# A change to a kernel

A Trainium2 kernel in raw Bass. Each change is traced through the code before it is run; then its result is given, and at the end why.

## The inputs

From the reference program:

~~~python
D_MODEL = 1024
BATCH = 1
SEQ = 1024
DEPTH = 1
DEC_BATCH = 8
DEC_SEQ = 8
PAST_LEN = 4096
PAGE_SIZE = 128
HEAD_DIM = 64
MIX_WIDTH = D_MODEL
RWKV_WIDTH = MIX_WIDTH // 2
ATTN_WIDTH = MIX_WIDTH - RWKV_WIDTH
RWKV_HEADS = RWKV_WIDTH // HEAD_DIM
ATTN_HEADS = ATTN_WIDTH // HEAD_DIM
DECAY_LORA = 32
AAA_LORA = 32
GATE_LORA = 96
RWKV_PROJ = 3 * RWKV_WIDTH + DECAY_LORA + AAA_LORA + GATE_LORA
IN_PROJ = RWKV_PROJ + 3 * ATTN_WIDTH
DILATED = ((128, 1), (512, 4), (2048, 16))
WIN_MAX = 2048
ROPE_THETA = 10000.0
N_GROUPS = 4
EXPERTS_PER_GROUP = 8
N_EXPERTS = N_GROUPS * EXPERTS_PER_GROUP
TOP_K_INNER = 2
EXPERT_FF = 256
PLE_DIM = 256
RMS_EPS = 1e-6
LNX_EPS = 1e-5 * HEAD_DIM
NEG_INF = -1e30
kernel_name = 'hymba_rwkv7_dilated_hmoe_step'
~~~

The reference program's inputs, by name, type and shape:

~~~text
x_prompt: float32 [1, 1024, 1024]
x_sample: float32 [8, 8, 1024]
cache_k_win: float32 [1, 8, 2048, 8, 64]
cache_v_win: float32 [1, 8, 2048, 8, 64]
state_wkv: float32 [1, 8, 8, 64, 64]
state_shift: float32 [1, 8, 1696]
p_prompt: float32 [1, 1, 1024, 256]
p_sample: float32 [1, 8, 8, 256]
norm_mix: float32 [1, 1024]
w_in: float32 [1, 1024, 3232]
mu_shift: float32 [1, 1696]
decay_w0: float32 [1, 512]
decay_w2: float32 [1, 32, 512]
iclr_a0: float32 [1, 512]
iclr_a2: float32 [1, 32, 512]
gate_g2: float32 [1, 96, 512]
k_k: float32 [1, 512]
k_a: float32 [1, 512]
r_k: float32 [1, 8, 64]
lnx_w: float32 [1, 512]
lnx_b: float32 [1, 512]
attn_out_norm: float32 [1, 512]
w_out: float32 [1, 1024, 1024]
norm_ffn: float32 [1, 1024]
router_group_w: float32 [1, 1024, 4]
router_group_b: float32 [1, 4]
router_expert_w: float32 [1, 1024, 32]
router_expert_b: float32 [1, 32]
expert_w_gate: float32 [1, 32, 1024, 256]
expert_w_up: float32 [1, 32, 1024, 256]
expert_w_down: float32 [1, 32, 256, 1024]
norm_ple: float32 [1, 1024]
ple_gate_w: float32 [1, 1024, 1024]
ple_proj: float32 [1, 256, 1024]
norm_final: float32 [1024]
~~~

## The kernel

This version passes the check below. Parts that the changes do not touch are left out, as marked.

~~~python
import numpy as np
import concourse.bass as bass
from concourse import mybir
from contextlib import ExitStack
D = 1024
KD = D // 128
S = 1024
NB, NT = 8, 8
TS = NB * NT
T = S + TS
CW = 64
NC = S // CW
NCH = NC + 1
H, E = 8, 64
RW = H * E
J = H // 2
LORA = 160
RP = 3 * RW + LORA
IP = RP + 3 * RW
TT = 9
CHUNKS = [(0, 352), (352, 352), (704, 384)]
# ... lines 22 to 52 left out
def raw_out(act, bank, n, raw, rows=128):
# ... lines 54 to 60 left out
def inputs(nc, g):
    with ExitStack() as ctx:
        sb = lambda n, s: ctx.enter_context(nc.sbuf_tensor(n, s, f32))
        sem = g.sems["inputs"].__getitem__
        bank = g.bank
# ... lines 66 to 70 left out
        edge, ends = g.edges[:, 3 * J:3 * J + 2, :], g.ends[:, 3 * J:3 * J + 2, :]
        rows = (128, 32)
        x_in = [sem(f"x{i}") for i in range(6)]
        squared, summed, meaned, rooted, normed, w_in, done, evac, tail, tail_evac, first, mixed, mixed_b, params = (
            sem(n) for n in NAMES["inputs"][6:])
        with nc.Block() as block:
# ... lines 77 to 100 left out
            def _(act):
                def squares(n, ks):
# ... lines 103 to 218 left out
def rwkv(nc, g):
    with ExitStack() as ctx:
        sb = lambda n, s: ctx.enter_context(nc.sbuf_tensor(n, s, f32))
# ... lines 222 to 238 left out
        st, w0t = sb("st", [128, 2, E]), sb("w0t", [128, E])
# ... lines 240 to 243 left out
        bank = g.bank
# ... lines 245 to 250 left out
        sn = flat(wt[:, :, :])[:, 0:NB * E].rearrange("p (b e) -> p b e", b=NB)
        yT, cen, squares = kk, flat(xb[:, :, :]), tmp
# ... lines 253 to 262 left out
        PER = {"z": 10, "x": 10, "t": 8}
# ... lines 264 to 266 left out
        turned_piece = lambda n: (SUBS[n][0], min(SUBS[n][1], NC - SUBS[n][0]))
# ... lines 268 to 275 left out
        at = {z: x for x, z in enumerate(SLOTS)}
        hs = lambda hh: slice(64 * hh, 64 * hh + 64)
        qs = lambda hh, c: hs(hh if c % 2 == 0 else 1 - hh)
# ... lines 279 to 284 stand in the diff
        def jobs(j):
# ... lines 286 to 304 left out
        s = g.sems["rwkv"] | g.sems["early"]
# ... lines 306 to 311 left out
        with nc.Block() as block:
            @block.sync
            def _(sp):
# ... lines 315 to 329 left out
                load_wg(0)
# ... lines 331 to 348 stand in the diff
                        next_w3("r", jn)
# ... lines 350 to 352 left out
                    if jn == J - 1:
                        for q in "rkv":
                            sp.wait_ge(s[q + "_mm"], 3 * J)
# ... lines 356 to 365 stand in the diff
            @block.tensor
            def _(pe):
# ... lines 368 to 372 left out
                def spread(of, out, part):
                    for tt in range(4 * part, min(4 * part + 4, TT)):
                        n = rows_of(tt)
                        for h in range(2):
                            mm = pe.matmul(out[E * h:E * h + E, 128 * (tt % 4):128 * (tt % 4) + n],
# ... lines 378 to 385 left out
                def job(j, q, n, rows=range(KD)):
# ... lines 387 to 391 left out
                    if rows[0] == 0 and i >= 3:
                        qb, nb, pb = todo[i - 3]
                        if pb is None:
                            pe.wait_ge(s["t_ev"], nb + 1)
                        else:
                            pe.wait_ge(s[qb + "_ev"], 3 * pb + nb + 1)
                    elif rows[0] == 0 and j == J:
                        pe.wait_ge(s["t_ev"], 6)
# ... lines 400 to 410 left out
                def attention_part(h):
# ... lines 412 to 416 left out
                    if h == 0:
                        pe.wait_ge(g.qkv_in, 16)
                        pe.wait_ge(s["b_xev"], PER["x"] * J)
                        pe.wait_ge(s["b_tev"], PER["t"] * J)
                    if kd == 0 and at_ >= 3:
                        qb, nb, pb = todo[at_ - 3]
                        if pb is None:
                            pe.wait_ge(s["t_ev"], 3 * (qb == "h") + nb + 1)
# ... lines 425 to 427 left out
                    if kd == KD - 1:
                        mm.then_inc(s["t_mm"], 1)
                def slot(j, x):
# ... lines 431 to 470 left out
                    elif z[0] == "bonus":
                        a, w = CHUNKS[z[1]]
                        pe.wait_ge(s["a_rkr"], j + 1)
                        mm = pe.matmul(out[:, 0:w], g.headones[:, :], tmp[:, a:a + w], start=True, stop=True)
                    elif z[0] == "gm":
                        pe.wait_ge(s["a_bk"], j + 1)
# ... lines 477 to 485 left out
                    elif z[0] == "v":
                        pe.wait_ge(s["a_v"], j + 1)
# ... lines 488 to 515 left out
                def between(j):
                    jn, jp = after(j), before(j)
                    ahead, behind = jn is not None, jp is not None
# ... lines 519 to 526 left out
                    if 0 <= j < J:
                        pe.wait_ge(s["b_xev"], PER["x"] * (j + 1))
                        pe.wait_ge(s["b_tev"], PER["t"] * (j + 1))
                        pe.wait_ge(s["v_ev"], 3 * j + 3)
                    if ahead and j <= 0:
# ... lines 532 to 534 left out
                    for n in range(3):
                        if ahead and n:
# ... lines 537 to 549 stand in the diff
                        group(3 + n)
                        if behind and n == 3:
                            pe.wait_ge(s["d_sq"], 3 * jp + 3)
                            head_sums(squares, bank[3]).then_inc(s["d_var"], 1)
                    if behind:
                        pe.wait_ge(s["d_rec"], jp + 1)
                        for part in range(3):
                            spread(stat, bank[NORM_SPREAD[part]], part).then_inc(s["d_bc"], 1)
                    for n in range(6):
                        if ahead:
                            job(j, "r", n // 2, halves[n % 2])
                        if behind and n == 1:
# ... lines 562 to 564 left out
                        if ahead and n == 1:
                            pe.wait_ge(s["a_sq"], jn + 1)
                            if behind:
                                pe.wait_ge(s["d_bcx"], 3 * jp + 1)
                            head_sums(tmp, bank[7]).then_inc(s["a_ss"], 1)
                        if ahead and n == 3:
                            pe.wait_ge(s["a_rec"], jn + 1)
                            if behind:
                                pe.wait_ge(s["d_bcx"], 3 * jp + 3)
                            for part in range(3):
                                spread(kstat, bank[KEY_SPREAD[part]], part).then_inc(s["a_nb"], 1)
# ... lines 576 to 580 left out
                def products_am(j):
                    pe.wait_ge(s["a_k"], j + 1)
# ... lines 583 to 595 left out
                def inverse_part(j, h):
# ... lines 597 to 600 left out
                    elif kind == "z":
                        pe.wait_ge(s["b_tev"], PER["t"] * j + 2 * (lv - 1) + sub + 1)
                    elif kind == "x":
                        if lv == 0:
                            pe.wait_ge(s["b_initx"], 2 * j + sub + 1)
                        pe.wait_ge(s["b_zev"], PER["z"] * j + 2 * lv + sub + 1)
                    else:
                        pe.wait_ge(s["b_xev"], PER["x"] * j + 2 * lv + sub + 1)
# ... lines 609 to 624 left out
                def step_u(j, c):
# ... lines 626 to 628 left out
                    if c < NC:
                        pe.wait_ge(s["c_sev"], (NC + 1) * j + c + 1)
# ... lines 631 to 635 left out
                    mm.then_inc(s["c_u"], 1)
# ... lines 637 to 639 left out
                    if c == 8:
                        pe.wait_ge(s["c_yev"], 2 * j + 1)
                    if c == NC:
                        pe.wait_ge(s["c_sev"], (NC + 1) * (j + 1))
                    for hh in range(2):
                        if c < NC:
                            pe.matmul(yout(c, hh), st[hs(hh), c % 2, :], query[hs(hh), c, :], start=True, stop=False)
                        else:
                            pe.matmul(yout(c, hh), g.ident[hs(hh), hs(hh)], w0s[hs(hh), 1, :, :], start=True, stop=False)
                def step_state(j, c):
                    pe.wait_ge(s["c_uev"], NCH * j + c + 1)
                    pe.wait_ge(s["c_uev1"], NCH * j + c + 1)
                    if c < NC:
                        for hh in range(2):
                            mm = pe.matmul(bank[2][hs(hh), SC], bkt[:, c, hh, :], uv[:, c, hh, :], start=False, stop=True)
                        mm.then_inc(s["c_s"], 1)
# ... lines 656 to 661 stand in the diff
                    def parts(n):
                        for h in todo[:n]:
# ... lines 664 to 675 left out
                    pe.wait_ge(s["a_query"], jp + 1)
# ... lines 677 to 679 left out
                    for c in range(NCH):
                        step_u(jp, c)
                        parts(1)
                        if j < J - 1 and c == 14:
                            pe.wait_ge(s["b_xev"], PER["x"] * (j + 1))
                            pe.wait_ge(s["b_tev"], PER["t"] * (j + 1))
# ... lines 686 to 698 left out
                        if j == J and c < 7:
                            attention_part(3 * KD + 2 * c + 1)
# ... lines 701 to 706 stand in the diff
                        mm = pe.matmul(bank[3][hs(hh), :], bkt[:, NC, hh, :], uvm[:, hh, :, :], start=True, stop=True)
                    mm.then_inc(s["c_s"], 1)
                pe.wait_ge(s["ready"], 1)
# ... lines 710 to 714 left out
            def _(act):
                def shift_out(j, q, n, b):
                    a, w = CHUNKS[n]
# ... lines 718 to 726 left out
                def attention_out(m):
                    i, n = m // 3, m % 3
                    a, w = CHUNKS[n]
                    act.wait_ge(s["t_mm"], m + 1)
                    act.activation((g.qr, g.kr)[i][:, a:a + w], bank[job_bank(J - 1, "qh"[i], n)][:, 0:w], ACT.Copy).then_inc(s["t_ev"], 1)
                def between(j):
                    jn, jp = after(j), before(j)
                    ahead, behind, own = jn is not None, jp is not None, 0 <= j < J
# ... lines 735 to 742 left out
                    def side(z):
# ... lines 744 to 746 left out
                        if z[0] == "start":
                            end = act.activation(w0s[:, :, :, :].rearrange("p a b t -> p b a t"),
                                                 b[:, 0:128].rearrange("p (b a t) -> p b a t", b=NB, a=2), ACT.Copy)
                        elif z[0] == "turn":
                            end = act.activation(w0t[:, :], b[:, 0:E], ACT.Copy)
                        elif z[0] in ("bk", "v"):
                            c0, c1 = 4 * z[1], min(4 * z[1] + 4, NCH)
                            if z[0] == "bk":
                                end = act.activation(bkt[:, c0:c1, :, :].rearrange("p c h e -> p (c h e)"), b[:, 0:128 * (c1 - c0)], ACT.Copy)
                            else:
                                for i in range(min(2, c1 - c0)):
                                    to = uv[64:128, c0 + i:c1:2, :, :].rearrange("p c h e -> p c (h e)")
                                    end = act.activation(to, b[64 * i:64 * i + 64, 0:128 * to.shape[1]].rearrange("p (c x) -> p c x", x=128), ACT.Copy)
# ... lines 760 to 766 stand in the diff
                        act.wait_ge(s["a_ar1"], j + 1)
                        act.activation(query[:, :, :], ar[:, :, 1, :], ACT.Copy).then_inc(s["a_query"], 1)
                    if ahead:
# ... lines 770 to 772 left out
                    if ahead and jn:
                        act.wait_ge(s["a_v"], jn)
                        act.wait_ge(s["a_rkr"], jn)
                        out("k", 0)
                    if ahead:
# ... lines 778 to 781 left out
                    if j == J - 1:
                        act.wait_ge(s["a_rkr"], J)
# ... lines 784 to 794 stand in the diff
                    if ahead and not jn:
# ... lines 796 to 798 left out
                    if ahead:
                        act.wait_ge(s["a_cum"], jn + 1)
                        act.activation(gain_before[:, :], cumb[:, :], ACT.Exp, scale=-LOGC)
                        out("k", 1)
                    if behind:
                        act.wait_ge(s["d_eps"], jp + 1)
                        act.activation(stat[:, :], stat[:, :], ACT.Sqrt).then_inc(s["d_root"], 1)
# ... lines 806 to 808 left out
                    if ahead:
# ... lines 810 to 812 left out
                        act.activation(gain[:, :], cum[:, :], ACT.Exp, scale=-LOGC).then_inc(s["a_exp"], 1)
                        act.wait_ge(s["a_kk"], jn + 1)
                        act.activation(tmp[:, :], kk[:, :], ACT.Square).then_inc(s["a_sq"], 1)
# ... lines 816 to 822 left out
                    if ahead:
                        act.wait_ge(s["a_max"], jn + 1)
                        act.activation(kstat[:, :], kstat[:, :], ACT.Sqrt).then_inc(s["a_root"], 1)
# ... lines 826 to 877 left out
            def _(dve):
# ... lines 879 to 890 left out
                        dve.tensor_copy(g.ends[:, J * KIND[q] + j, :], raw[:, S::NT + 1]).then_inc(s["ends"], 1)
# ... lines 892 to 902 left out
                    dve.tensor_tensor(cumb[:, :], cum[:, :], lw[:, :], ALU.subtract).then_inc(s["a_cum"], 1)
# ... lines 904 to 914 left out
                def between(j):
                    jn, jp = after(j), before(j)
                    ahead, behind, own = jn is not None, jp is not None, 0 <= j < J
# ... lines 918 to 960 left out
                        dve.tensor_scalar(stat[0:64, 16:18], bank[3][0:64, 16:18], 1.0 / E, LNX_EPS, ALU.mult, ALU.add).then_inc(s["d_eps"], 1)
# ... lines 962 to 971 left out
                    if behind:
                        for n, (a, w) in enumerate(SPANS):
                            dve.wait_ge(s["d_bc"], 3 * jp + n + 1)
                            dve.scalar_tensor_tensor(out=cen[:, a:a + w], in0=cen[:, a:a + w], scalar=param("lnx_w", jp),
                                                     in1=bank[NORM_SPREAD[n]][:, 0:w], op0=ALU.mult, op1=ALU.mult).then_inc(s["d_bcx"], 1)
# ... lines 977 to 980 left out
                    if behind:
                        dve.drain()
                        for n, (a, w) in enumerate(CHUNKS):
                            dve.wait_ge(s["g_mm"], 3 * jp + n + 1)
                            dve.tensor_tensor(cen[:, a:a + w], cen[:, a:a + w], bank[job_bank(j, "g", n)][:, 0:w], ALU.mult).then_inc(s["g_ev"], 1)
                    if ahead:
                        dve.wait_ge(s["a_ss"], jn + 1)
                        dve.tensor_scalar(kstat[:, 0:16], bank[7][:, 0:16], 1e-24, None, ALU.max)
                        dve.tensor_scalar(kstat[0:64, 16:18], bank[7][0:64, 16:18], 1e-24, None, ALU.max).then_inc(s["a_max"], 1)
# ... lines 990 to 992 left out
                    if ahead:
                        dve.wait_ge(s["a_root"], jn + 1)
                        dve.reciprocal(kstat[:, :], kstat[:, :]).then_inc(s["a_rec"], 1)
                    if own:
                        pairs(3)
                    if ahead:
                        for n, (a, w) in enumerate(SPANS):
                            dve.wait_ge(s["a_nb"], 3 * jn + n + 1)
                            dve.tensor_tensor(kk[:, a:a + w], kk[:, a:a + w], bank[KEY_SPREAD[n]][:, 0:w], ALU.mult).then_inc(s["a_nbx"], 1)
# ... lines 1002 to 1010 left out
                    if ahead:
                        if own:
                            wait_made(dve, j, at[("v", 4)])
                            dve.wait_ge(s["a_query"], j + 1)
                        dve.drain()
                        dve.wait_ge(s["a_exp"], jn + 1)
                        dve.scalar_tensor_tensor(out=ar[:, :, 0, :], in0=c3(kk[:, :]), scalar=-1.0, in1=c3(gain_before[:, :]), op0=ALU.mult, op1=ALU.mult)
                        dve.tensor_tensor(bk[:, :, 0, :], c3(tmp[:, :]), c3(gain_inv[:, :]), ALU.mult).then_inc(s["a_k"], 1)
                        dve.tensor_tensor(bk[:, :, 1, :], c3(k[:, :]), c3(gain_inv[:, :]), ALU.mult).then_inc(s["a_bk"], 1)
# ... lines 1020 to 1022 left out
                        dve.tensor_tensor(ar[:, :, 1, :], c3(r[:, :]), c3(gain[:, :]), ALU.mult).then_inc(s["a_ar1"], 1)
                        dve.scalar_tensor_tensor(out=tmp[:, :], in0=r[:, :], scalar=param("r_k", jn), in1=k[:, :], op0=ALU.mult, op1=ALU.mult).then_inc(s["a_rkr"], 1)
                        shift_in(jn, "v", 0)
                        shift_in(jn, "v", 1)
                def first_parts(j):
                    cs = lambda sub: slice(8 * sub, 8 * sub + 8)
                    x = xa[j % 2]
                    for sub in range(2):
# ... lines 1031 to 1033 left out
                        dve.tensor_tensor(x[:, cs(sub), :], b3(bank[MB[sub]], 8), br(g.m_level[:, 0, :], 8), ALU.mult)
                        dve.tensor_tensor(alow[:, cs(sub), :], b3(bank[EB[sub]], 8), br(g.m_low[:, 0, :], 8), ALU.mult)
# ... lines 1036 to 1042 stand in the diff
                    for sub in range(2):
                        dve.tensor_tensor(xb[:, cs(sub), :], xb[:, cs(sub), :], br(g.m_eye[:, :], 8), ALU.add).then_inc(s["b_initx"], 1)
                def inverse_out(j, h):
                    sub, lv, kind = h % 2, level(h), kind_of(h)
                    ev, od = b3(bank[EB[sub]], 4), b3(bank[OB[sub]], 4)
                    dve.wait_ge(s["b_" + kind], PER[kind] * j + 2 * lv + sub + 1)
# ... lines 1049 to 1060 left out
                def inverse_and_steps(j):
                    jp = before(j)
                    todo = list(range(PARTS)) if j < J else []
                    def parts(n):
                        for h in todo[:n]:
                            inverse_out(j, h)
# ... lines 1067 to 1073 stand in the diff
                        shift_in(j, "v", 2).then_inc(s["a_v"], 1)
                    if jp is None:
                        parts(PARTS)
                        return
                    for c in range(NCH):
                        dve.wait_ge(s["c_u"], NCH * jp + c + 1)
                        dve.tensor_copy(uv[0:64, c, 1, :], bank[1][0:64, 0:E]).then_inc(s["c_uev1"], 1)
                        parts(1)
                        if c < NC:
                            dve.wait_ge(s["c_s"], (NC + 1) * jp + c + 1)
                            dve.tensor_scalar(st[:, (c + 1) % 2, :], bank[2][:, SC], chunk_gain[:, jp % 2, c:c + 1], None, ALU.mult).then_inc(s["c_sev"], 1)
                        parts(1)
                    dve.drain()
                    dve.wait_ge(s["c_uev"], NCH * (jp + 1))
                    dve.wait_ge(s["c_y"], NCH * (jp + 1))
# ... lines 1089 to 1091 left out
                    last.then_inc(s["c_um"], 1)
                    dve.wait_ge(s["c_s"], (NC + 1) * (jp + 1))
                    dve.tensor_tensor(sn[:, :, :], bank[3][:, :].rearrange("p (b e) -> p b e", b=NB), s0[jp % 2][:, :, :], ALU.add)
                    dve.drain()
                    dve.tensor_tensor(sn[:, :, :], sn[:, :, :], seq_gain[:, jp % 2, :].unsqueeze(2).broadcast_to([128, NB, E]), ALU.mult).then_inc(s["d_in"], 1)
# ... lines 1097 to 1101 left out
                dve.memset(raw_r[:, 0:1], 0.0).then_inc(s["ready"], 1)
# ... lines 1103 to 1107 left out
SCALE = E ** -0.5
NSEL = 1280
KB = NSEL // 128
def attention(nc, g):
# ... lines 1112 to 1119 stand in the diff
        qr, kr = g.qr[:, 0:T], g.kr
        vt = sb("vt", [128, TT, 128])
# ... lines 1122 to 1133 left out
        s = g.sems["attention"]
# ... lines 1135 to 1137 left out
        TURNS = [(0, 4), (4, 4), (8, 3)]
# ... lines 1139 to 1152 left out
        for x, z in enumerate(slots):
# ... lines 1154 to 1158 left out
        def wait_slot_read(pe, j, x):
            pe.wait_ge(free[x % 2], uses(x % 2) * j + x // 2 + 1)
# ... lines 1161 to 1168 stand in the diff
                for j in range(J):
                    sp.wait_ge(s["q_done"], 2 * j + 2)
                    sp.dma_start(g.o_kT[128 * j:128 * j + 128, :], kr[:, :]).then_inc(s["q_outs"], 16)
                    sp.wait_ge(s["v_ev"], 3 * j + 3)
                    sp.dma_start(g.o_v[0:S, :].rearrange("(t p) c -> p t c", p=128)[:, :, 128 * j:128 * j + 128], vt[:, 0:8, :]).then_inc(s["q_outs"], 16)
                    sp.dma_start(g.o_v[S:T, 128 * j:128 * j + 128], vt[0:64, 8, :]).then_inc(s["q_outs"], 16)
                    sp.wait_ge(s["d_scored"], j + 1)
                    sp.dma_start(g.cache[:, :], g.d_vcj[j]).then_inc(s["vc_in"], 16)
                    if j + 1 < J:
                        sp.wait_ge(s["v_mm"], 3 * j + 3)
                        sp.dma_start(w3[:, :, :, :], g.d_wqkv[j + 1]).then_inc(s["q_w"], 16)
# ... lines 1180 to 1196 stand in the diff
                pool.drain()
                pool.memset(qd[:, :, :, :], 0.0).then_inc(s["zeroed"], 1)
                g.clear(pool, "feed_forward")
            @block.tensor
            def _(pe):
                def project(j):
                    if j:
                        pe.wait_ge(s["q_w"], 16 * j)
                    else:
                        pe.wait_ge(g.qkv_in, 16)
                    for i in range(2 if j else 0):
                        for n, (a, w) in enumerate(CHUNKS):
                            if i and n:
                                pe.wait_ge(free[n - 1], uses(n - 1) * j)
                            for k in range(KD):
# ... lines 1212 to 1218 stand in the diff
                                if j:
                                    pe.wait_ge(s["q_ev"], 6 * (j - 1) + 3 * n + c + 1)
                                pe.matmul(bank[QK[n][c]][:, 0:w], rot[:, :], (qr, kr)[n][:, a:a + w], start=True, stop=True).then_inc(s["q_rot"], 1)
# ... lines 1222 to 1401 left out
            def _(dve):
# ... lines 1403 to 1463 left out
                def decode_pick(j):
# ... lines 1465 to 1467 left out
                    dve.wait_ge(s["d_valued"], j + 1)
# ... lines 1469 to 1479 stand in the diff
                    for i in range(8):
# ... lines 1481 to 1500 left out
G, EPG, NE, FF = 4, 8, 32, 256
# ... lines 1502 to 1506 left out
NW, NX = 4, 3
# ... lines 1508 to 1510 left out
TURNS = [(e,) for e in range(SINGLES - 4 * len(PAIRED))]
# ... lines 1512 to 1514 left out
IN_TURN = [e for places in TURNS for e in places]
load_of = {e: n for n, e in enumerate(IN_TURN)}
turn_of = lambda e: next(u for u, places in enumerate(TURNS) if e in places)
# ... lines 1518 to 1520 left out
WSIZE = 2 * KD * FF + 2 * D
def rows_of(t):
    return min(128, T - 128 * t)
def split_weights(x):
    gate, up, down = x[:, 0:KD * FF], x[:, KD * FF:2 * KD * FF], x[:, 2 * KD * FF:WSIZE]
# ... lines 1526 to 1539 left out
def feed_forward(nc, g):
    with ExitStack() as ctx:
        sb = lambda n, s, d=f32: ctx.enter_context(nc.sbuf_tensor(n, s, d))
        bank = g.bank
# ... lines 1544 to 1584 left out
        s = g.sems["feed_forward"]
        kept, w_in, wd_in, xg_in = ([s[f"{n}{i}"] for i in range(m)] for n, m in (("kept", 3), ("w", NW), ("wd", NW), ("x", NX)))
        LOADS = ((gain, g.d_ffn_gain), (wr, g.d_wr), (br, g.d_br), (upper, g.d_upper), (iota, g.d_iota),
                 (w4, g.d_w4), (w32, g.d_w32), (fixed, g.d_fixed), (i32t, g.d_i32t), (valid, g.d_valid), (tokv, g.d_tokv), (pad_a, g.d_pad_a))
        with nc.Block() as block:
            @block.sync
            def _(sp):
                for dst, src in LOADS:
                    if dst is i32t:
                        sp.wait_ge(s["summed"], 1)
                    sp.dma_start(dst, src).then_inc(s["consts"], 16)
# ... lines 1596 to 1598 left out
                for t in range(TT):
                    sp.wait_ge(s["xnorm"], t + 1)
                    sp.dma_start(g.xn[128 * t:128 * t + 128, :], xn[:, t % 3, :]).then_inc(kept[t % 3], 16)
# ... lines 1602 to 1608 left out
                for u in range(turn_of(IN_TURN[NE - NW - 1]) + 2):
                    for m in (load_of[e] + NW for e in TURNS[u]):
                        if m < NE:
                            which = sp.value_load(order[0:1, IN_TURN[m]:IN_TURN[m] + 1], min_val=0, max_val=NE - 1)
                            sp.wait_ge(s["up"], u + 1)
                            load_chosen_up(sp, g, weights[m % NW], which, w_in[m % NW])
                    for m in (load_of[e] + NW for e in TURNS[u - 1] if u):
                        if m < NE:
# ... lines 1617 to 1624 stand in the diff
                pool.memset(g.h[64:128, TT - 1, :], 0.0).then_inc(s["zeroed"], 1)
                for i in range(3):
                    pool.wait_ge(kept[i], 16 * len(range(i, TT, 3)))
                pool.wait_ge(s["idx"], 1)
                for u, places in enumerate(TURNS):
                    if u == next(n for n, places in enumerate(TURNS) if max(places) >= NW):
# ... lines 1631 to 1633 left out
                    for i, e in enumerate(places):
# ... lines 1635 to 1638 left out
            def _(pe):
                def project(t):
                    r = rows_of(t)
                    for part, rows in ((0, g.rwT), (1, g.attT)):
# ... lines 1643 to 1651 left out
                        for i in range(2):
                            if t:
                                pe.wait_ge(s["evicted"], 4 * (t - 1) + 2 * part + i + 1)
                            for k in range(J):
                                if t == 0 and i == 0:
                                    if part == 0:
                                        if k == 0:
                                            pe.wait_ge(g.rw_in, 32)
                                        pe.wait_ge(g.wo_in[k], 16)
                                    else:
                                        pe.wait_ge(s["gained"], k + 1)
                                mm = pe.matmul(bank[2 * part + i][:, :], rows[:, k, 128 * t:128 * t + 128], wo[:, J * part + k, 512 * i:512 * i + 512],
                                               start=(k == 0), stop=(k == J - 1))
# ... lines 1665 to 1714 left out
                def up(u):
# ... lines 1716 to 1739 left out
                def down(u):
# ... lines 1741 to 2056 left out
def later_passes(nc, g):
    with ExitStack() as ctx:
        sb = lambda n, s, d=f32: ctx.enter_context(nc.sbuf_tensor(n, s, d))
        bank = g.bank
# ... lines 2061 to 2183 left out
def finish(nc, g):
    with ExitStack() as ctx:
        sb = lambda n, s: ctx.enter_context(nc.sbuf_tensor(n, s, f32))
        sem = g.sems["finish"].__getitem__
        bank = g.bank
# ... lines 2189 to 2318 left out
CACHE_POSITIONS = [x for x in range(1536) if x % 16 < 8] + list(range(1536, 2048))
def masks():
# ... lines 2321 to 2336 left out
    rot = np.zeros((128, 128))
# ... lines 2338 to 2342 left out
    count = log_count(np.arange(128)[:, None] + (S - 128) - np.arange(S)[None, :])
    r = np.arange(128)
    mcache = log_count(2048 + (r % NT)[:, None] - np.array(CACHE_POSITIONS)[None, :])
    token = NT * (r // 16) + r % NT
    own = np.arange(TS)[None, :]
    mnew = np.where(token[:, None] // NT == own // NT, log_count(token[:, None] % NT - own % NT), -8e30)
# ... lines 2349 to 2356 left out
    return dict(routing, mcache=f(mcache), mnew=f(mnew), own_tok=f(token[:, None] == own), own_half=f(own_half), cos=f(np.cos(ang)), sin=f(np.sin(ang)), rot=f(rot), count=f(count), m_low=f(low), m_level=f(level), m_pair=f(pair), m_seq=f(mseq), m_eye=f(two(s == t)),
                keep=f(np.broadcast_to(keep, (128, T))), ones=f(np.ones((128, 128))), headones=f(p // E == q // E), ident=f(p == q),
                center=f((p == q) - (p // E == q // E) / E), headsel=f(p // E == np.arange(2)[None, :]))
def lay_out(i):
# ... lines 2361 to 2383 left out
    return dict(masks(), kcj=kcj, wqkv=wqkv, wrkv=wrkv, x=x, wout=c(a["w_out"][0]), ffn_gain=over(a["norm_ffn"][0]), final_gain=over(a["norm_final"]),
# ... lines 2385 to 2388 left out
                edges=c(edges), stT=c(a["state_wkv"][0].transpose(1, 3, 0, 2).reshape(RW, NB * E)))
OUTS = dict(ends=(128, 3 * J + 2, 1 + NB), pwkv=(RW, E), swkv=(RW, NB * E), kT=(RW, T), v=(T, RW), y=(T, D))
NAMES = dict(
# ... lines 2392 to 2402 stand in the diff
    feed_forward="summed meaned rooted gained projected evicted added zeroed squared f_meaned f_rooted consts xnorm turned evac logits lev "
                 "p_in shifted exped counted ranked placed found idx ordered p_done p_out "
                 "x_turned xev up silu gated h_turned h down yev stored0 stored1 kept0 kept1 kept2 w0 w1 w2 w3 wd0 wd1 wd2 wd3 x0 x1 x2",
    later_passes="tok_in zero_in scat idx_in x_in turned xev up silu h down yev stored w0 w1 rows combined y0 y1",
    finish="gain_in combined squared meaned rooted normed turned evac gates sigd updated y_squared y_meaned y_rooted y_ready outs y0 y1 y2 y3")
NAMES = {stage: names.split() for stage, names in NAMES.items()}
class Parts:
    def __init__(self):
        self.sems, self.held = {}, {}
    def take(self, nc, stage):
        self.held[stage] = ExitStack()
        self.sems[stage] = {n: self.held[stage].enter_context(nc.semaphore(f"{stage}_{n}")) for n in NAMES[stage]}
# ... lines 2415 to 2417 left out
    def clear(self, pool, *stages):
        for stage in stages:
            for semaphore in self.sems[stage].values():
                pool.sem_clear(semaphore)
def build(nc, g):
    with ExitStack() as ctx:
        sb = lambda n, s, d=f32: ctx.enter_context(nc.sbuf_tensor(n, s, d))
        g.bank = [ctx.enter_context(nc.psum_tensor(f"bank{i}", [128, 512], f32)) for i in range(8)]
        for stage in ("early", "kept", "inputs", "rwkv"):
# ... lines 2427 to 2432 stand in the diff
            def _(pool):
# ... lines 2434 to 2437 left out
        g.xn = nc.dram_tensor("xn_rows", (TT * 128, D), f32, kind="Internal").ap()
        g.rw = nc.dram_tensor("rw_rows", (RW, T), f32, kind="Internal").ap()
        g.yb = nc.dram_tensor("y_rows", (sum(CAPS), D), f32, kind="Internal").ap()
        g.yb2 = nc.dram_tensor("y_rows_later", (NE * CAP, D), f32, kind="Internal").ap()
        g.h = sb("h", [128, TT, D])
        g.ss = sb("ss", [128, TT])
        with ExitStack() as mix:
            sm = lambda n, s, d=f32: mix.enter_context(nc.sbuf_tensor(n, s, d))
# ... lines 2446 to 2451 stand in the diff
                g.constants = [(g.ident[:, :], g.d_ident)]
                g.headones, g.center, g.headsel = se("headones", [128, 128]), se("center", [128, 128]), se("headsel", [128, 2])
                g.m_low, g.m_level, g.m_pair = se("m_low", [128, 2, CW]), se("m_level", [128, 7, CW]), se("m_pair", [128, 2, 128])
                g.m_seq, g.m_eye, g.keep = se("m_seq", [128, NB]), se("m_eye", [128, CW]), se("keep", [128, T])
                g.constants += [(g.headones[:, :], g.d_headones), (g.center[:, :], g.d_center), (g.headsel[:, :], g.d_headsel), (g.m_low[:, :, :], g.d_m_low), (g.m_level[:, :, :], g.d_m_level),
                                (g.m_pair[:, :, :], g.d_m_pair), (g.m_seq[:, :], g.d_m_seq), (g.m_eye[:, :], g.d_m_eye), (g.keep[:, :], g.d_keep)]
                g.ends, g.edges = se("ends", [128, 3 * J + 2, 1 + NB]), se("edges", [128, 3 * J + 2, NB])
# ... lines 2459 to 2487 left out
def kernel(**inputs):
# ... lines 2489 to 2499 left out
    ends = np.asarray(r["out_ends"]).transpose(1, 0, 2).reshape(-1, 1 + NB)[:RP]
# ... lines 2501 to 2508 left out
~~~

## The check

Each version is built for the chip and then run in the instruction-level simulator with its race detector on. The run must end, and the outputs must be finite and agree with the reference within bounds. A version can fail by a data race, a semaphore race, a deadlock, NaN or inf, wrong values, a read of memory that it has not written, or a refusal by the build. The simulator fills memory that was never written with NaN and refuses most reads of bytes that still belong to an earlier tile.

## Change 1, to the kernel above

~~~diff
--- before.py
+++ after.py
@@ -279,6 +279,7 @@
         both = lambda x: x.rearrange("p a t -> p (a t)")
         SC = slice(448, 512)
         CENTER, NORM_SPREAD, KEY_SPREAD = (7, 2, 3), (7, 2, 3), (2, 3, 7)
+        center_bank = lambda j, n: bank[(7, 1, 0)[n] if j == J - 1 else CENTER[n]]
         param = lambda name, j: g.prm[:, PC[name] + j:PC[name] + j + 1]
         before = lambda j: j - 1 if j >= 1 else None
         after = lambda j: j + 1 if j + 1 < J else None
@@ -331,18 +332,26 @@
                 load_wg(1)
                 for j in range(-1, J + 1):
                     jn, jp = after(j), before(j)
+                    if j == J:
+                        sp.wait_ge(s["a_rkr"], J)
+                        sp.wait_ge(s["b_xev"], PER["x"] * J)
+                        sp.wait_ge(s["b_tev"], PER["t"] * J)
+                        sp.dma_start(g.cos, g.d_cos).then_inc(g.turn_in, 16)
+                        sp.dma_start(g.sin, g.d_sin).then_inc(g.turn_in, 16)
+                        sp.wait_ge(s["c_sev"], (NC + 1) * (J - 1) + NB + 4)
+                        sp.dma_start(g.rot, g.d_rot).then_inc(g.turn_in, 16)
                     if jp is not None:
                         sp.wait_ge(s["c_sev"], (NC + 1) * (jp + 1))
-                        sp.dma_start(g.o_pwkv[128 * jp:128 * jp + 128, :], st[:, NC % 2, :]).then_inc(s["c_outs"], 16)
+                        sp.dma_start(g.o_pwkv[128 * jp:128 * jp + 128, :], st[:, NC % 2, :]).then_inc(g.c_outs, 16)
                         sp.wait_ge(s["d_in"], jp + 1)
-                        sp.dma_start(g.o_swkv[128 * jp:128 * jp + 128, :], sn[:, :, :].rearrange("p b v -> p (b v)")).then_inc(s["c_outs"], 16)
+                        sp.dma_start(g.o_swkv[128 * jp:128 * jp + 128, :], sn[:, :, :].rearrange("p b v -> p (b v)")).then_inc(g.c_outs, 16)
                         if jp + 2 < J:
                             load_s0(jp + 2)
                     if jn is not None:
                         next_w3("k", jn)
                     if jp is not None:
                         sp.wait_ge(s["g_ev"], 3 * jp + 3)
-                        sp.dma_start(g.rw[128 * jp:128 * jp + 128, :], cen).then_inc(s["rw_out"], 16)
+                        sp.dma_start(g.rw[128 * jp:128 * jp + 128, :], cen).then_inc(g.rw_out, 16)
                         if jp + 2 < J:
                             load_wg(jp + 2)
                     if jn is not None:
@@ -356,10 +365,7 @@
                         sp.dma_start(g.w3[:, :], g.d_wqkv[0].rearrange("p k i c -> p (k i c)")).then_inc(g.qkv_in, 16)
                     if jn == J - 1:
                         sp.wait_ge(s["ends"], 3 * J)
-                        sp.dma_start(g.o_ends, g.ends[:, :, :]).then_inc(s["out_ends"], 16)
-                sp.wait_ge(s["out_ends"], 16)
-                sp.wait_ge(s["c_outs"], 32 * J)
-                sp.wait_ge(s["rw_out"], 16 * J)
+                        sp.dma_start(g.o_ends, g.ends[:, :, :]).then_inc(g.out_ends, 16)
             @block.gpsimd
             def _(pool):
                 g.clear(pool, "attention")
@@ -537,13 +543,8 @@
                             job(j, "w", n)
                             job(j, "a", n)
                         group(n)
-                    if behind:
-                        pe.wait_ge(s["c_yev"], 2 * (jp + 1))
-                        pe.wait_ge(s["c_last"], jp + 1)
-                        for n, (a, w) in enumerate(CHUNKS):
-                            if n == 2:
-                                pe.wait_ge(s["d_in"], jp + 1)
-                            pe.matmul(bank[CENTER[n]][:, 0:w], g.center[:, :], yT[:, a:a + w], start=True, stop=True).then_inc(s["d_mean"], 1)
+                    if behind and ahead or j == J - 1:
+                        centers(jp)
                     for n in range(6):
                         if ahead and j >= 0 and n >= 2:
                             job(j, "k", n // 2, halves[n % 2])
@@ -656,6 +657,14 @@
                     for hh in range(2):
                         mm = pe.matmul(yout(c, hh), uv[:, c, hh, :], gm[:, c, hh, CW:128], start=False, stop=True)
                     mm.then_inc(s["c_y"], 1)
+                def centers(jp):
+                    for n, (a, w) in enumerate(CHUNKS):
+                        pe.wait_ge(s["c_yev"], 2 * jp + min(n + 1, 2))
+                        if n == 2:
+                            pe.wait_ge(s["c_last"], jp + 1)
+                            if jp < J - 1:
+                                pe.wait_ge(s["d_in"], jp + 1)
+                        pe.matmul(center_bank(jp, n)[:, 0:w], g.center[:, :], yT[:, a:a + w], start=True, stop=True).then_inc(s["d_mean"], 1)
                 def inverse_and_steps(j):
                     jp = before(j)
                     todo = list(range(PARTS)) if j < J else []
@@ -701,6 +710,8 @@
                     if j == J - 1:
                         attention_part(6)
                         attention_part(7)
+                    if j == J:
+                        centers(jp)
                     pe.wait_ge(s["c_um"], jp + 1)
                     pe.wait_ge(s["c_yev"], 2 * (jp + 1))
                     for hh in range(2):
@@ -760,7 +771,7 @@
                         else:
                             c0, m = SUBS[z[1]] if z[0] == "bv" else turned_piece(z[1])
                             if z == ("turned", 0) and behind:
-                                act.wait_ge(s["c_outs"], 32 * (jp + 1))
+                                act.wait_ge(g.c_outs, 32 * (jp + 1))
                             end = act.activation((bv if z[0] == "bv" else wt)[:, c0:c0 + m, :], b[:, 0:m * CW].rearrange("p (c x) -> p c x", c=m), ACT.Copy)
                         end.then_inc(free[x % 2], 1)
                     if own:
@@ -784,11 +795,11 @@
                         attention_out(0)
                     if behind:
                         if jp:
-                            act.wait_ge(s["rw_out"], 16 * jp)
+                            act.wait_ge(g.rw_out, 16 * jp)
                         for n, (a, w) in enumerate(CHUNKS):
                             act.wait_ge(s["d_mean"], 3 * jp + n + 1)
-                            act.activation(squares[:, a:a + w], bank[CENTER[n]][:, 0:w], ACT.Square)
-                            act.activation(cen[:, a:a + w], bank[CENTER[n]][:, 0:w], ACT.Copy).then_inc(s["d_sq"], 1)
+                            act.activation(squares[:, a:a + w], center_bank(jp, n)[:, 0:w], ACT.Square)
+                            act.activation(cen[:, a:a + w], center_bank(jp, n)[:, 0:w], ACT.Copy).then_inc(s["d_sq"], 1)
                     if own:
                         side(("bk", 0))
                         side(("v", 0))
@@ -1036,7 +1047,7 @@
                         dve.drain()
                         dve.tensor_tensor(x[:, cs(sub), :], x[:, cs(sub), :], br(g.m_eye[:, :], 8), ALU.add)
                         if sub == 0 and j >= 2:
-                            dve.wait_ge(s["rw_out"], 16 * (j - 1))
+                            dve.wait_ge(g.rw_out, 16 * (j - 1))
                         dve.tensor_tensor(xb[:, evens(sub), :], b3(bank[EB[sub]], 8)[:, 0:8:2, :], br(g.m_level[:, 5, :], 4), ALU.mult)
                         dve.tensor_tensor(xb[:, odds(sub), :], b3(bank[OB[sub]], 4), br(g.m_level[:, 5, :], 4), ALU.mult).then_inc(s["b_init"], 1)
                     dve.drain()
@@ -1067,7 +1078,7 @@
                         del todo[:n]
                     if jp is not None:
                         if jp:
-                            dve.wait_ge(s["c_outs"], 32 * jp)
+                            dve.wait_ge(g.c_outs, 32 * jp)
                         dve.memset(st[:, 0, :], 0.0).then_inc(s["c_sev"], 1)
                     if j < J:
                         first_parts(j)
@@ -1112,8 +1123,8 @@
     with ExitStack() as ctx:
         sb = lambda n, s: ctx.enter_context(nc.sbuf_tensor(n, s, f32))
         bank = g.bank
-        cos, sin = sb("cos", [128, T]), sb("sin", [128, T])
-        rot, count = sb("rot", [128, 128]), sb("count", [128, S])
+        cos, sin, rot = g.cos, g.sin, g.rot
+        count = sb("count", [128, S])
         mcache, mnew = sb("mcache", [128, NSEL]), sb("mnew", [128, TS])
         own_tok, own_half = sb("own_tok", [128, TS]), sb("own_half", [128, 2, 128])
         w3 = g.w3[:, :].rearrange("p (k i c) -> p k i c", i=3, k=KD)
@@ -1161,8 +1172,7 @@
         with nc.Block() as block:
             @block.sync
             def _(sp):
-                for dst, src in ((cos, g.d_cos), (sin, g.d_sin), (rot, g.d_rot), (count, g.d_count), (mcache, g.d_mcache),
-                                 (mnew, g.d_mnew), (own_tok, g.d_own_tok)):
+                for dst, src in ((count, g.d_count), (mcache, g.d_mcache), (mnew, g.d_mnew), (own_tok, g.d_own_tok)):
                     sp.dma_start(dst[:, :], src).then_inc(s["tables"], 16)
                 sp.dma_start(own_half[:, :, :], g.d_own_half).then_inc(s["tables"], 16)
                 sp.dma_start(g.cache[:, :], g.d_kcj[0]).then_inc(s["k_in"], 16)
@@ -1180,17 +1190,18 @@
                         sp.wait_ge(s["d_valued"], j + 1)
                         sp.dma_start(g.cache[:, :], g.d_kcj[j + 1]).then_inc(s["k_in"], 16)
                 sp.wait_ge(s["v_mm"], 3 * J)
-                sp.dma_start(g.rwT[:, 3:J, :], g.rw.rearrange("(j p) t -> p j t", p=128)[:, 3:J, :]).then_inc(g.rw_in, 16)
                 sp.dma_start(g.h[:, 0:8, :], g.d_x[0:S, :].rearrange("(t p) d -> p t d", p=128)).then_inc(g.x_in, 16)
                 sp.dma_start(g.h[0:TS, 8, :], g.d_x[S:T, :]).then_inc(g.x_in, 16)
                 sp.wait_ge(s["s_qk"], 8 * J)
                 sp.wait_ge(s["d_scored"], J)
                 sp.wait_ge(s["q_outs"], 48 * J)
-                sp.dma_start(g.rwT[:, 0:3, :], g.rw.rearrange("(j p) t -> p j t", p=128)[:, 0:3, :]).then_inc(g.rw_in, 16)
+                sp.wait_ge(g.rw_out, 16 * J)
+                sp.dma_start(g.rwT[:, :, :], g.rw.rearrange("(j p) t -> p j t", p=128)).then_inc(g.rw_in, 16)
                 sp.wait_ge(s["d_valued"], J)
                 for k in range(KD):
                     sp.dma_start(g.wo[:, k, :], g.d_wout[128 * k:128 * k + 128, :]).then_inc(g.wo_in[k], 16)
-                sp.wait_ge(s["q_outs"], 48 * J)
+                sp.wait_ge(g.c_outs, 32 * J)
+                sp.wait_ge(g.out_ends, 16)
             @block.gpsimd
             def _(pool):
                 pool.memset(vt[64:128, TT - 1, :], 0.0)
@@ -1212,7 +1223,7 @@
                                 mm = pe.matmul(bank[QK[i][n]][:, 0:w], w3[:, k, i, :], g.uT[:, k, a:a + w], start=(k == 0), stop=(k == KD - 1))
                             mm.then_inc(s["q_mm"], 1)
                     if j == 0:
-                        pe.wait_ge(s["tables"], 128)
+                        pe.wait_ge(g.turn_in, 48)
                     for n, (t0, m) in enumerate(VJ):
                         if n < 2:
                             for c, (a, w) in enumerate(CHUNKS):
@@ -1469,11 +1480,13 @@
                     dve.scalar_tensor_tensor(out=picked[:, :, :], in0=bank[2][:, 0:256].rearrange("p (a c) -> p a c", a=2), scalar=drtotal[:, 0:1],
                                              in1=own_half[:, :, :], op0=ALU.mult, op1=ALU.mult).then_inc(s["d_pick"], 1)
                 dve.wait_ge(s["zeroed"], 1)
-                dve.wait_ge(s["tables"], 128)
+                dve.wait_ge(g.turn_in, 48)
                 for j in range(J):
                     if j >= 2:
                         add_squares(j - 1)
                     rotate(j)
+                    if j == 0:
+                        dve.wait_ge(s["tables"], 80)
                     soften(j, 0)
                     soften(j, 1)
                     decode_soften(j)
@@ -1617,8 +1630,10 @@
                             which = sp.value_load(order[0:1, IN_TURN[m]:IN_TURN[m] + 1], min_val=0, max_val=NE - 1)
                             sp.wait_ge(s["down"], u)
                             load_chosen_down(sp, g, weights[m % NW], which, wd_in[m % NW])
-                sp.wait_ge(s["down"], turn_of(IN_TURN[NE - 3]) + 1)
+                sp.wait_ge(s["down"], turn_of(IN_TURN[NE - 4]) + 1)
                 for k in range(KD):
+                    if k == WSIZE // D:
+                        sp.wait_ge(s["up"], turn_of(IN_TURN[NE - 3]) + 1)
                     sp.dma_start(g.wp[:, k, :], g.d_pgate[128 * k:128 * k + 128, :]).then_inc(g.wp_in[k], 16)
             @block.gpsimd
             def _(pool):
@@ -2392,11 +2407,11 @@
     early="s_const k_mm w3_r w3_k w3_v wwa_in0 edges",
     inputs="x0 x1 x2 x3 x4 x5 squared summed meaned rooted normed w_in done evac tail tail_evac first mixed mixed_b params",
     rwkv="wwa_in1 wg_in0 wg_in1 s0_in0 s0_in1 v_mm r_mm w_mm a_mm g_mm k_ev v_ev r_ev w_ev a_ev g_ev "
-                 "ends out_ends a_cum a_kk a_sq a_ss a_max a_root a_rec a_nb a_nbx a_exp a_k a_bk a_v a_rkr a_ar1 a_query "
+                 "ends a_cum a_kk a_sq a_ss a_max a_root a_rec a_nb a_nbx a_exp a_k a_bk a_v a_rkr a_ar1 a_query "
                  "b_am b_init b_initx b_slot b_free0 b_free1 b_z b_zev b_x b_xev b_t b_tev "
-                 "c_u c_uev c_uev1 c_s c_sev c_y c_yev c_last c_um c_outs "
-                 "d_in d_mean d_sq d_var d_eps d_root d_rec d_bc d_bcx rw_out ready t_mm t_ev",
-    kept="qkv_in mixed_in rw_in wo0 wo1 wo2 wo3 wo4 wo5 wo6 wo7 wp0 wp1 wp2 wp3 wp4 wp5 wp6 wp7",
+                 "c_u c_uev c_uev1 c_s c_sev c_y c_yev c_last c_um "
+                 "d_in d_mean d_sq d_var d_eps d_root d_rec d_bc d_bcx ready t_mm t_ev",
+    kept="qkv_in mixed_in rw_in turn_in c_outs rw_out out_ends wo0 wo1 wo2 wo3 wo4 wo5 wo6 wo7 wp0 wp1 wp2 wp3 wp4 wp5 wp6 wp7",
     attention="tables q_w q_mm q_ev q_rot q_done qd_done v_mm v_ev q_outs k_in vc_in zeroed "
                  "s_qk s_neg s_exp s_rt s_slot s_free0 s_free1 s_pv s_oev sq_done "
                  "d_scored d_read d_raised d_exped d_valued d_pick",
@@ -2427,6 +2442,7 @@
             g.take(nc, stage)
         g.s_const = g.sems["early"]["s_const"]
         g.qkv_in, g.x_in, g.rw_in = (g.sems["kept"][n] for n in ("qkv_in", "mixed_in", "rw_in"))
+        g.turn_in, g.c_outs, g.rw_out, g.out_ends = (g.sems["kept"][n] for n in ("turn_in", "c_outs", "rw_out", "out_ends"))
         g.wo_in, g.wp_in = ([g.sems["kept"][f"{n}{k}"] for k in range(KD)] for n in ("wo", "wp"))
         with nc.Block() as block:
             @block.gpsimd
@@ -2446,6 +2462,8 @@
             g.w3 = sm("w3", [128, 3 * KD * 128])
             g.mixed = sm("mixed", [128, (2 * J + 1) * T])
             g.qr, g.kr = g.mixed[:, 0:T + 1 + NB], g.mixed[:, T + 1 + NB:2 * T + 1 + NB]
+            g.cos, g.sin = g.mixed[:, 3 * T:4 * T], g.mixed[:, 7 * T:8 * T]
+            g.rot = g.mixed[:, 2 * T + 1 + NB + NB * E:2 * T + 1 + NB + NB * E + 128]
             with ExitStack() as early:
                 se = lambda n, s, d=f32: early.enter_context(nc.sbuf_tensor(n, s, d))
                 g.uT = g.h[:, :, :].rearrange("p t d -> p (t d)")[:, 0:KD * T].rearrange("p (k t) -> p k t", k=KD)
~~~

### Trace

1. The diff, in order.
- `center_bank`: banks 7, 1, 0 for `j == J - 1`, otherwise 7, 2, 3.
- SP in rwkv: at `j == J` loads cos, sin, rot into parts of `g.mixed` on `turn_in`. `c_outs`, `rw_out` and `out_ends` move to kept semaphores, and the three closing waits go.
- PE: `centers(jp)` replaces the inline block. For the last head pair it runs in `inverse_and_steps(J)`, before the `c_um` wait.
- ACT reads `center_bank`. ACT and DVE waits are renamed.
- Attention: cos, sin, rot become views, `tables` carries five loads, and `turn_in` 48 guards rotation. The rwT load becomes one DMA. `c_outs` and `out_ends` are waited on last.
- Feed-forward: `wp` loads wait in two stages.
- Names and views are declared.

2. Counts. cos, sin and rot give 3·16 = 48, which matches `turn_in` 48. `tables` gets count, mcache, mnew, own_tok, own_half: 5·16 = 80, which matches the new DVE wait. `c_outs` gets two DMAs per pair, 8·16 = 128 = 32·J. `rw_out` gets 4·16 = 64 = 16·J. All four kept names exist before use through `g.sems["kept"]`. Counts agree.

3. rot placement. sn is `flat(wt)[:, 0:512]`, and rot sits 512 columns past 2T+9, which suggests chunks 8 and 9 of wt (wt's own base is left out). The wait is 17·3 + 8 + 4 = 63. The memset for jp = 3 brings `c_sev` to 52, and chunk c brings it to 53 + c, so 63 means c = 10. `step_u` for c = 8 and 9 was issued earlier on PE, whose matmuls complete in program order. If wt starts there, those reads are over, and the load hits no live chunk.

4. cos at 3T:4T and sin at 7T:8T. They wait for `a_rkr` 4, `b_xev` 40 and `b_tev` 32, the end of the last inverse. Which rwkv buffers lie there is left out. The later attT layout is left out too, so sin against attT cannot be settled.

5. Are the operands of early centers ready? For n = 0 yT columns 0:352 are chunks 0 to 5, and `c_yev` 2·3+1 = 7 is the first evacuation. For n = 1 (352:704) it waits for 8. For n = 2 (704:1088) it waits for 8 and `c_last` 4, covering the decode chunk. Bank 1 held u: `step_state(NC)` has waited for both `c_uev` and `c_uev1`, so its readers are done. Bank 0's role is not printed; if it held y, `c_yev` 8 covers it. No deadlock shows: `c_um` needs `c_uev` and `c_y`, both ahead of centers.

6. The removed wait. The inline block had, at n == 2, `pe.wait_ge(s["d_in"], jp + 1)`. It covered bank 3, which DVE reads in `dve.tensor_tensor(sn..., bank[3]...)`. Now it applies only for `jp < J - 1`. Does PE write bank 3 later for jp = 3? In `between(J)`: `pe.wait_ge(s["d_sq"], 3 * jp + 3)` and then `head_sums(squares, bank[3])`. `d_sq` comes from ACT, after `d_mean`, and `d_mean` now precedes the bank 3 state matmul. The ACT lines printed there wait for `rw_out` 48 and `d_mean` only. So 12 on `d_sq` says nothing of DVE's read of bank 3. By the Trainium skill's page on PSUM, a TensorE write and a VectorE read of the same bank and quadrant at once is a collision. On the printed lines nothing orders the pair; lines 519 to 526 and 735 to 742 are left out and could hold a wait.

7. The spread into bank 3 waits for `d_rec`, which is a DVE increment issued behind the sn work on DVE's queue, so that later write is covered. Only `head_sums` is exposed.

8. The removed closing waits in rwkv. `st` is `sb("st", ...)` inside rwkv's ExitStack, so its bytes are free for attention's `sb` tensors. The last `o_pwkv` DMA reads `st` and is counted by `c_outs` only. Within rwkv the largest waits for `c_outs` are 96 (`32 * jp` on DVE, jp = 3) and, on ACT, 32·(jp+1) for an own pair, again 96. Nothing before the end of attention waits for 128. Whether an attention tensor lands on `st` depends on left-out allocations.

9. The same question for sn, whose bytes belong to `g.mixed`. The last `o_swkv` DMA reads sn, apparently from column 2T+9. In attention SP issues one load to `g.rwT[:, :, :]`. Its previous form loaded rows 0:3 only after `q_outs`, which fits rows 0:3 lying over qr and kr at 0:2T+9, and hence over sn in row 2. Before it stand `v_mm`, `s_qk`, `d_scored`, `q_outs` 192 and `rw_out` 64. `c_outs` 128 comes after it. Does `rw_out` imply `c_outs`, since both DMAs left the SP queue? The Trainium skill's DMA page states that completion is not FIFO per issuing engine, but an earlier descriptor on one ring has finished reading when a later one completes. Semaphore writes are strongly ordered on each engine. Both copies have 128 partitions outermost and so use the same 16 engines, and `o_swkv` was issued before the rw store. The sn read is therefore finished on each engine by `rw_out` 64, and the chip's behaviour favours this one. A detector that credits semaphores alone would still see no order.

10. The same argument does not help `st` against attention's first loads, such as `count`, or Pool's memset of vt: neither waits for any rwkv output DMA. Likewise cen, the source of the last rw store, is in xb. If xb is an rwkv `sb` tensor, that store is also still open when attention starts.

11. `g.ends`: taken from early, waited for only at attention's end. Where early closes is left out.

12. Feed-forward. `wp` now waits for `down` of an earlier expert, then from `k == WSIZE // D` = (4096+2048)/1024 = 6 for `up` of NE-3. WSIZE is 6144 columns, so rows k = 0..5 fill one weight slot and 6, 7 reach the gate part of the next. Gate weights are done after `up`. That holds if wp aliases those slots in order.

13. Weighing. Counts, the rot address and the yT readiness hold. Two unordered pairs remain on the printed lines: PE's `head_sums` in bank 3 against DVE's sn read (step 6), and output DMAs still reading rwkv memory while attention reuses it (steps 8 and 10). Left-out waits or a lucky layout could close either. The bank 3 pair comes first. The forecast is a data race.

Verdict before the run: it fails with a data race (chance of passing: 38 in 100).

### Result

The version failed with a data race.

~~~text
PsumBankConflict: PSUM bank conflict (core 0): PE WRITE(bank3) and the earlier DVE READ(bank3) both use PSUM bank 3, partitions 0-31, and nothing orders them: the earlier instruction is DVE instruction #738 and engine PE is only synchronized with DVE instructions through #737.
Prior Instruction I-7490 : DVE TensorTensor wait:S[rwkv_c_s]>=68 out=[dt.float32@mixed_set+2185:[[9792, 128], [1, 512]]] in=[dt.float32@bank3_set:[[512, 128], [1, 512]], dt.float32@s01_set:[[512, 128], [1, 512]]] op=AluOpType.add 
Current Instruction I-5625 :  PE Matmult wait:S[rwkv_d_sq]>=12 out=[dt.float32@bank3_set:[[512, 128], [1, 2]]] in=[dt.float32@headsel_set:[[2, 128], [1, 2]], dt.float32@mixed_set+6528:[[9792, 128], [1, 128]]] start_tensor_calc=True stop_tensor_calc=True tile_size=(128, 128) tile_position=(0, 0) 
~~~

## Trying a fix

Step 6 found this pair: PE's `head_sums` write of bank 3 at `rwkv_d_sq` 12 against DVE #738, the `sn` add at `rwkv_c_s` 68. PE knows DVE only through #737. The write needs `d_in` 4, incremented after that add; waiting there keeps the centers early.

~~~diff
--- before.py
+++ after.py
@@ -552,4 +552,6 @@
                         if behind and n == 3:
                             pe.wait_ge(s["d_sq"], 3 * jp + 3)
+                            if jp == J - 1:
+                                pe.wait_ge(s["d_in"], jp + 1)
                             head_sums(squares, bank[3]).then_inc(s["d_var"], 1)
                     if behind:
~~~

`d_in` reaches 4 only after the `sn` add has read bank 3, so the last `head_sums` is ordered behind it. DVE needs `c_s` 68 for that, which PE has already issued, so no deadlock arises. The risk is a hidden second fault: output DMAs from `st`, `sn` or `cen` still open when attention reuses memory, as steps 8 to 10 feared. Chance of passing: 77 in 100.

The patched version deadlocked.

~~~text
DeadlockException: Deadlock detected!
simulate(): machine quiescent with 19 timeline(s) still parked — deadlock:
  core 0 I-10934: parked on SemWait { wait: SyncWait { sync_type: semaphore, id: 148, ant_name: Some("feed_forward_xnorm"), wait_mode: sem_ge_imm, wait_value: Some(1), wait_reg: None }, receive_overhead_ns: 0 }
  core 0 I-11847: parked on SemWait { wait: SyncWait { sync_type: semaphore, id: 207, ant_name: Some("feed_forward_kept0"), wait_mode: sem_ge_imm, wait_value: Some(48), wait_reg: None }, receive_overhead_ns: 8 }
  core 0 I-12021: parked on SemWait { wait: SyncWait { sync_type: semaphore, id: 109, ant_name: Some("kept_rw_in"), wait_mode: sem_ge_imm, wait_value: Some(32), wait_reg: None }, receive_overhead_ns: 12 }
  core 0 I-13904: parked on DeviceAcquire { device: Engine { engine: Activation, component: WAIT_STAGE }, role: OTHER, parts: DeviceParts { mask: 65535, mode: 0 } }
[cut]
~~~

### A second try, on top of the first

The first fault is gone: the bank 3 pair is no longer reported, and the run now ends in a deadlock that it hid. One parked instruction waits for `kept_rw_in` 32, which is PE's `pe.wait_ge(g.rw_in, 32)` in feed-forward's `project`. Before the change attention loaded `g.rwT` with two DMAs, rows `3:J` and rows `0:3`, hence 2·16 = 32. The change merged them into one, so `rw_in` stops at 16. PE never projects, so `xnorm` stays below 1 (SP) and `kept0` below 48 (Pool); the Activation line is likely downstream too, and the list is cut. Step 2's counts missed this one. The wait has to match one DMA, 16, which still covers all J rows. Splitting the load again would only undo the merge.

~~~diff
--- before.py
+++ after.py
@@ -1674,5 +1674,5 @@
                                     if part == 0:
                                         if k == 0:
-                                            pe.wait_ge(g.rw_in, 32)
+                                            pe.wait_ge(g.rw_in, 16)
                                         pe.wait_ge(g.wo_in[k], 16)
                                     else:
~~~

With 16 the wait is met exactly when the single load of `g.rwT` has landed, so PE starts the projection and the chain to `xnorm` and `kept0` runs. The run reached feed-forward with no race reported before it, which speaks for the attention stage. What remains is a left-out second wait for `rw_in` 32, or the earlier `wp` loads overlapping weight slots still being read. Chance of passing: 84 in 100.

The patched version passed the check.

The run confirms both waits: the first try alone removed the bank 3 report, and with `rw_in` at 16 the run ends with outputs in bounds, though the patched version was not run on a chip. The patch cures both faults. It gives up the overlap of the last `head_sums` with the `sn` add and multiply, and keeps the early centers and the single `g.rwT` load. It leaves the late `c_outs` wait of steps 8 to 10 alone.

## Why change 1 failed

The rule for the race is the Trainium skill's PSUM page: two engines on one bank and quadrant must be ordered. Before the change the last center matmul waited for `d_in`, and `d_sq` followed from that matmul, so `head_sums` was ordered behind the read without a wait of its own. On a chip an overlap raises `PSUM_COLLISION`, and colliding reads mostly return wrong data, so the results can be wrong on a chip (not run).

The rule for the deadlock is that a wait for at least a count is met only if the increments issued can add up to it. A DMA adds 16 here, so two loads supplied the count that feed-forward waits for, and the merged one supplies half of it.

The trace in hindsight. Step 6 decided it, with the exact pair and the moved wait. Its doubt over left-out lines is settled by the message.

Step 2's "Counts agree" holds for the four semaphores it counts and is false for `rw_in`, which it leaves out. The deadlock after the first try is that second fault. Step 13's "Counts" hold repeats the error.

The printed offset 2185 = 2·1088 + 9 confirms the base guessed in steps 3 and 9. Step 10 goes too far for `count`: SP issues both that load and the earlier `st` store over 128 partitions, so a partition's bytes pass through the same ring in both, and there a later packet's write comes after an earlier packet's read. Its point about Pool's memset of `vt` holds only if `vt` lies on `st`, which the printed lines do not show. The patched version leaves that order as it was, and the check reported nothing there.

To carry over. When a producer is moved ahead of a bank's next use, recheck every later writer of that bank whose only wait descends from that producer. When two DMAs on a semaphore become one, recount its waits in later stages too.
